# A change to a kernel

A Trainium2 kernel in raw Bass. Each change is traced through the code before it is run; then its result is given, and at the end why.

## The inputs

From the reference program:

~~~python
D_MODEL = 2048
BATCH = 1
SEQ = 256
DEPTH = 1
MLA_HEADS = 8
QK_NOPE = 128
QK_ROPE = 64
V_HEAD = 128
Q_LORA = 512
KV_LORA = 512
ROPE_THETA = 10000.0
SWA_Q_HEADS = 16
SWA_KV_HEADS = 2
SWA_GROUP = SWA_Q_HEADS // SWA_KV_HEADS
SWA_HEAD_DIM = 64
WINDOW = 128
BLOCK = 128
REL_BUCKETS = 32
REL_MAX_DIST = 128
MLP_HIDDEN = 4 * D_MODEL
EPS = 1e-6
MLA_WIDTH = MLA_HEADS * V_HEAD
SWA_WIDTH = SWA_Q_HEADS * SWA_HEAD_DIM
MIX_WIDTH = MLA_WIDTH + SWA_WIDTH
SWA_KV_WIDTH = SWA_KV_HEADS * SWA_HEAD_DIM
IN_WIDTH = Q_LORA + KV_LORA + QK_ROPE + SWA_WIDTH + 2 * SWA_KV_WIDTH
IN_SPLIT_POINTS = (
    Q_LORA,
    Q_LORA + KV_LORA,
    Q_LORA + KV_LORA + QK_ROPE,
    Q_LORA + KV_LORA + QK_ROPE + SWA_WIDTH,
    Q_LORA + KV_LORA + QK_ROPE + SWA_WIDTH + SWA_KV_WIDTH,
)
N_MEM = 256
D_MIX = D_MODEL
D_DELTA = D_MIX // 2
D_CONV = D_MIX - D_DELTA
DN_HEADS = 8
DN_HEAD_DIM = D_DELTA // DN_HEADS
DN_CONV_W = 4
DN_CHUNK = 64
CF_CONV_W = 31
XA_HEADS = 4
def setup_inputs(seed=0):
    out = dict(first_inputs(seed))
    for name, value in second_inputs(seed + 1).items():
        if name != "x":
            out[name + "_2"] = value
    return out
def setup_inputs(seed=0):
    import zlib
    import numpy as np
    out = dict(_drawn_inputs(seed))
    spreads = {}
    factors = {'q_a_norm': 6.762,
     'kv_a_norm': 4.733,
     'sinks': 5.742,
     'norm_mix_g_2': 3.559,
     'dn_norm_g_2': 8.0,
     'cf_dw_b_2': 3.141,
     'cf_ln_g_2': 19.651,
     'cf_ln_b_2': 19.602,
     'norm_xa_g_2': 8.0,
     'norm_mem_g_2': 8.0,
     'norm_mlp_g_2': 12.626,
     'norm_final_g_2': 8.004}
    for name, (base, spread) in spreads.items():
        noise = np.random.default_rng([zlib.crc32(name.encode()), seed]).standard_normal(out[name].shape)
        drawn = base * np.exp(spread * noise) if base else spread * noise
        out[name] = __import__('jax').numpy.asarray(drawn.astype(out[name].dtype))
    for name, factor in factors.items():
        out[name] = (out[name] * factor).astype(out[name].dtype)
    return out
~~~

## The kernel

This version passes the check below. Parts that the changes do not touch are left out, as marked.

~~~python
from contextlib import ExitStack
import numpy as np
import concourse.bass as bass
from concourse import mybir
P = 128
F32 = mybir.dt.float32
F32R = mybir.dt.float32r
BF16 = mybir.dt.bfloat16
I32 = mybir.dt.int32
ALU = mybir.AluOpType
ACT = mybir.ActivationFunctionType
AX = mybir.AxisListType.X
ADD, SUB, MUL, MAX, MIN = ALU.add, ALU.subtract, ALU.mult, ALU.max, ALU.min
# ... lines 14 to 29 left out
def constants():
# ... lines 31 to 34 left out
    parts = [
        ("ident", (i == j) * 1.0),
# ... lines 37 to 51 left out
    parts.append(("ident32", (i % 32 == j[:, 0:32]) * 1.0))
# ... lines 53 to 55 left out
    at, cols = 0, []
# ... lines 57 to 63 left out
        self.engine, self.passed = engine, {}
    def wait_ge(self, name, sem, value):
        if self.passed.get(name, 0) < value:
            self.passed[name] = value
            self.engine.wait_ge(sem, value)
# ... lines 69 to 78 left out
    def up(self, sig, *key, by=1, frees=None):
        n = self.count[sig] = self.count.get(sig, 0) + by
        self.value[(sig, *key)] = n
        for use in () if frees is None else frees if isinstance(frees, (list, tuple)) else (frees,):
            self.emptied.setdefault(use.n, {})[sig] = n
        return (self.sems and self.sems[sig]), by
# ... lines 85 to 90 left out
    def at(self, sig, *key):
        if self.counted is None:
            return sig, None, 0
        return sig, self.sems[sig], self.counted.value[(sig, *key)]
# ... lines 95 to 102 left out
        self.bank, self.n, self.before = bank, n, before
# ... lines 104 to 114 left out
class Memory:
    def __init__(self, nc, A, out):
        base = -(-nc.sbuf_base // 64) * 64
        at = [base]
# ... lines 119 to 153 left out
        self.ps = [nc.alloc_psum_tensor(f"ps{i}", [P, 512], F32) for i in range(8)]
# ... lines 155 to 187 left out
        self.S = arena("S", [P, 2, 2, 2, 2, P], 59904)
# ... lines 189 to 215 left out
        self.E0 = arena("E0", [P, 8, P], 17408)
# ... lines 217 to 249 left out
    def bank(self, use):
        return self.ps[use.bank][:, :]
# ... lines 252 to 263 left out
    def turned(self, nm, part, kt):
        if nm in ("ln_c0", "ln_c1"):
            return self.CT[:, part, 4 * int(nm[-1]) + kt, :]
        return (self.HT if nm in ("lnm1", "lnmix") else self.XT)[:, part, kt, :]
    def moving(self, key, part, kt):
        if key[0] == "q":
            return self.CT[:, part, kt, :]
        if key[:2] == "kv":
            return self.CT[:, part, 4 + kt, :]
        if key[:3] in ("m1d", "m2d"):
            return self.hidden(key[:2], part, int(key[3]) % 2, kt)
        return (self.HT if key in ("mix", "w_out_2", "xo") or key[:3] == "m1u" else self.XT)[:, part, kt, :]
    def hidden(self, tag, part, b, kt):
        return (self.XT if tag == "m1" else self.HT)[:, part, 8 * b + kt, :]
# ... lines 278 to 281 left out
    def hidden_pair(self, tag, part, b, k):
        X = self.XT if tag == "m1" else self.HT
        return X[:, part, 8 * b + k:8 * b + k + 2, :].rearrange("p a t -> p (a t)")
TILES = (slice(0, 64), slice(64, P))
QUARTERS = tuple(slice(32 * n, 32 * n + 32) for n in range(4))
def small_blocks(t, part=0):
    return t[:, 2 * part:2 * part + 2, :].rearrange("p a (e c) -> p (a e) c", e=4)
def blocks(t, part=0):
    return t[:, 4 * part:4 * part + 4, :].rearrange("p a (e c) -> p (a e) c", e=2)
# ... lines 291 to 304 left out
class Half:
    def __init__(self, **kw):
        self.key, self.i, self.k2, self.w, self.first, self.end, self.acc = (
            kw[n] for n in ("key", "i", "k2", "w", "first", "end", "acc"))
class Plan:
# ... lines 310 to 316 left out
    def do(self, name, *args):
        self.steps.append((name, args))
# ... lines 319 to 322 left out
    def bank(self):
        i, before = self.empty.pop(0)
        self.uses += 1
        return Use(i, self.uses, before)
    def free(self, use):
        self.empty.append((use.bank, use.n))
    def banks(self, n):
        got = []
        for _ in range(n):
            got.append(self.bank())
            self.free(got[-1])
        return got
    def sum_bank(self, gs, tb):
        i, before = self.sums[gs][tb]
# ... lines 337 to 348 left out
    def add(self, key, W, kts, chunks, segs=None):
# ... lines 350 to 353 left out
        for ci, ka, kb in segs:
            first = ci not in begun
            begun[ci] = begun.get(ci, 0) + kb - ka
            full.append((ci, ka, kb, first, begun[ci] == nk))
# ... lines 358 to 372 left out
    def product(self, key, evict, rows_ready, by_block=None):
        chunks, segs = self.next_product(key)
        gset, acc = {}, {}
        for seg in segs:
            ci, ka, kb, first, last_seg = seg
            c0, w = chunks[ci]
            if first:
# ... lines 380 to 383 left out
            for k2 in range(ka, kb - 4 if ends else kb, 2):
# ... lines 385 to 389 left out
                self.do("half", Half(key=key, i=i, k2=k2, w=w, first=first and k2 == ka, end=end, acc=acc[ci]))
# ... lines 391 to 401 left out
    def product_turned(self, key, evict, rows_ready):
        chunks, segs = self.next_product(key)
        for ci, ka, kb, _, _ in segs:
# ... lines 405 to 411 left out
            for k2 in range(ka, kb, 2):
# ... lines 413 to 418 left out
                self.do("half_turned", Half(key=key, i=i, k2=k2, w=w, first=k2 == ka, end=end, acc=own))
# ... lines 420 to 446 left out
def plan_all(A):
# ... lines 448 to 835 left out
        def silu(g4):
            p.do("cln_scale", g4)
            yield
            p.do("cln_affine", g4)
            yield
            yield from sigmoid("cln", g4)
            yield
            p.do("cln_mul", g4)
            yield
        yield from rr(silu(0), chain(one_step(), silu(1)))
        while not p.had("xs free"):
            yield
        p.do("cln_high", 0)
        yield
        p.do("cln_low", 0)
        p.do("cln_high", 1)
        for kt in range(8, 12):
            p.now("mixed", kt)
        yield
        p.do("cln_low", 1)
        for kt in range(12, 16):
            p.now("mixed", kt)
        yield
    def gen_delta():
        for b in range(2):
            yield
            p.do("d_steps", b, *p.banks(2))
            yield
            p.do("d_mask", b)
            yield
            p.do("d_exp", b)
            yield
            p.do("d_rows", b, *p.banks(2))
            yield
            for hb in range(2):
                p.do("d_pairs", b, hb, *p.banks(2 if b else 3))
                yield
            while b == 1 and not p.had("out summed", 0):
                yield
            p.do("d_blocks", b)
# ... lines 876 to 888 stand in the diff
                p.do("d_seen", *p.banks(2))
                yield
            p.do("d_new", b, *p.banks(2))
            p.now("values")
            yield
            p.do("d_cross", b, *p.banks(2))
            yield
            p.do("d_fix", b, *p.banks(2))
            yield
            got = []
            for hb in range(2):
                got += p.banks(1)
                got.append(p.bank())
                if b == 0:
                    p.free(got[-1])
            p.do("d_out", b, *got)
            if b == 1:
                p.now("xs free")
                yield
                p.do("d_state", got[1], got[3])
                p.free(got[1])
                p.free(got[3])
            p.bg.append(gen_o(b))
    def gen_o(b):
        yield
        p.do("o_square", b)
        yield
        p.do("o_sum", b)
        p.now("out summed", b)
        yield
        while not p.had("levels", 1):
            yield
        p.do("o_rsqrt", b)
        yield
        p.do("o_newton", b)
        yield
        p.do("o_scale", b)
        yield
        for i in range(2):
            while not p.had("z", i, b):
# ... lines 929 to 939 left out
    def gen_z():
# ... lines 941 to 949 left out
        while not p.had("turned", 1, 2):
# ... lines 951 to 1054 left out
def tensor_program(pe, on, m, M, plan):
    up, at, freed = M.up, M.at, M.freed
    ident = m.cst("ident")
# ... lines 1058 to 1071 left out
    def first_gain(b):
# ... lines 1073 to 1077 left out
        pe.transpose(bk[:, 0:16], m.GRA[:, :], ident[0:16, 0:16]).then_inc(*up("prep.t", "gain0"))
    @named
    def half(x):
        for kk in range(2):
            kt = x.k2 + kk
            wh, wl = (t[:, x.i % NR, kk * x.w:(kk + 1) * x.w] for t in (m.WH, m.WL))
            start, stop = x.first and kk == 0, x.end and kk == 1
            for tb in range(2):
                o = m.bank(x.acc[tb])[:, 0:x.w]
                xh, xl = (m.moving(x.key, part, kt)[:, tb * P:(tb + 1) * P] for part in range(2))
# ... lines 1088 to 1099 left out
    def half_block(key, i, k0, w, tb, acc):
        o = m.bank(acc)[:, 0:w]
        for kt in range(k0, k0 + 4):
            r, kk = i + (kt - k0) // 2, kt % 2
            wh, wl = (t[:, r % NR, kk * w:(kk + 1) * w] for t in (m.WH, m.WL))
            xh, xl = (m.moving(key, part, kt)[:, tb * P:(tb + 1) * P] for part in range(2))
# ... lines 1106 to 1112 left out
    def half_turned(x):
        XX = m.HT if x.key[:2] == "m1" else m.XT
        for n in range(4):
            o = m.bank(x.acc[n])
            for kk in range(2):
# ... lines 1118 to 1120 left out
                start, stop = x.first and kk == 0, x.end and kk == 1
# ... lines 1122 to 1147 left out
    def norm_turn(nm, c, pr, b):
# ... lines 1149 to 1155 left out
        for q in range(2):
            for tb in range(2):
                o = (2 * pr + q) * P
                t = pe.transpose(bk[:, q * 256 + tb * P:q * 256 + (tb + 1) * P], m.normed(nm, tb, c)[:, o:o + P],
                                 ident)
        t.then_inc(*up(nm + ".t", c, pr))
    @named
    def columns(b):
# ... lines 1164 to 1167 left out
        pe.transpose(bk[:, 0:112], m.GR[:, :], ident[0:112, 0:112])
        on.wait_ge(*at("ld_rows2"))
        pe.transpose(bk[:, 112:208], m.GR2[0:96, 0, :], ident[0:96, 0:96])
        pe.transpose(bk[:, 208:332], m.GR2[0:124, 1, :], ident[0:124, 0:124])
        pe.transpose(bk[:, 332:456], m.GR2[0:124, 2, :], ident[0:124, 0:124]).then_inc(*up("prep.t", "columns"))
    @named
    def bias_rest(b):
# ... lines 1175 to 1177 left out
        pe.transpose(m.bank(b)[:, 0:3], m.GR3[0:3, :], ident[0:3, 0:3]).then_inc(*up("prep.t", "col2"))
# ... lines 1179 to 1192 left out
    def bias(k, g2, b):
        bk = m.bank(b)
        on.wait_ge(*at("bias.a", "turned", k, g2))
# ... lines 1196 to 1198 left out
        for g in range(8):
            for part in range(3):
                t = pe.matmul(bk[:, g * 64:(g + 1) * 64], m.OHT[:, g2, g * P:(g + 1) * P], m.RBB[:, part, :],
                              start=part == 0, stop=part == 2)
        t.then_inc(*up("bias.t", "bias", k, g2))
    @named
    def krope_turn(b):
# ... lines 1206 to 1209 left out
        for tb in range(2):
            t = pe.transpose(bk[:, tb * P:(tb + 1) * P], m.KZ[:, tb, :], ident)
        t.then_inc(*up("rope.t", "k"))
    @named
    def swa_keys(b):
# ... lines 1215 to 1218 left out
        for g in range(2):
            for tb in range(2):
                t = pe.transpose(bk[:, g * 256 + tb * P:g * 256 + (tb + 1) * P],
                                 m.KD[:, tb, g, :, :].rearrange("p a d -> p (a d)"), ident)
        t.then_inc(*up("swa.t", "keys"))
    @named
    def swa_queries(pr, b):
# ... lines 1226 to 1231 left out
        for i in range(2):
            for tb in range(2):
                c = 64 + 128 * (2 * pr + i)
                t = pe.transpose(bk[:, i * 256 + tb * P:i * 256 + (tb + 1) * P], m.PS[:, tb, c:c + 128], ident)
# ... lines 1236 to 1254 left out
    def swa_turn(par, hg, *bs):
        sb = m.S[:, par, :, :, :, :]
        on.wait_ge(*at(f"swa{par}.v", "divided", hg))
        for tb, b in enumerate(bs):
            for s in freed(b):
                on.wait_ge(*s)
            for i in range(4):
                t = pe.transpose(m.bank(b)[:, i * P:(i + 1) * P], sb[:, i % 2, i // 2, tb, :], ident)
            t.then_inc(*up(f"swa{par}.t", "turn", hg, tb))
    @named
    def swa_value(par, hg, b):
        bk, g = m.bank(b), hg // 2
        on.wait_ge(*at(f"swa{par}.a", "turned", hg))
        on.wait_ge(*at(f"swa{par}.v", "turned", hg))
# ... lines 1269 to 1279 left out
    def mla_turn(h, hq, b0, b1):
# ... lines 1281 to 1286 left out
        for tb in range(2):
            pe.transpose(bk[:, tb * P:(tb + 1) * P], m.Q[:, tb, 192 * h:192 * h + 128], ident)
        on.wait_ge(*at("rope.v", hq))
        for tb in range(2):
            t = pe.transpose(bk[:, 256 + tb * P:256 + (tb + 1) * P], m.Q[:, tb, 192 * h + 64:192 * h + 192], ident)
# ... lines 1292 to 1297 left out
        for tb in range(2):
            t = pe.transpose(bk[:, tb * P:(tb + 1) * P], m.KV[:, tb, 256 * h:256 * h + 128], ident)
# ... lines 1300 to 1313 left out
    def mla_probs(h, b):
# ... lines 1315 to 1318 left out
        for j in range(3):
            t = pe.transpose(bk[:, j * P:(j + 1) * P], m.HB[h % 6]["PP"][:, j * P:(j + 1) * P], ident)
# ... lines 1321 to 1331 left out
    def gate_turn(c, *bs):
        on.wait_ge(*at("mix.v", "gated", c))
        for pr, b in enumerate(bs):
# ... lines 1335 to 1337 left out
            for i in range(2):
                for tb in range(2):
                    o = c * 512 + (2 * pr + i) * P
                    t = pe.transpose(bk[:, i * 256 + tb * P:i * 256 + (tb + 1) * P], m.GA[:, tb, o:o + P], ident)
            t.then_inc(*up("mix.t", "gated", c, pr))
    @named
    def qkv_turn(kind, c, n, *bs):
        on.wait_ge(*at("mix.a", 4 + n))
        on.wait_ge(*at("mix.v", 4 + n))
        for pr, b in enumerate(bs):
# ... lines 1348 to 1350 left out
            for i in range(2):
                for tb in range(2):
                    o = (2 * pr + i) * P
                    t = pe.transpose(bk[:, i * 256 + tb * P:i * 256 + (tb + 1) * P], m.QB[:, tb, o:o + P], ident)
            t.then_inc(*up("qkv.t", "turn", n, pr))
    @named
    def v_turn(c, n, *bs):
        on.wait_ge(*at("qkv.v", "mul", n))
        for tb, b in enumerate(bs):
            for s in freed(b):
                on.wait_ge(*s)
            for i in range(4):
                t = pe.transpose(m.bank(b)[:, i * P:(i + 1) * P], m.QA[n % 2][:, i, tb * P:(tb + 1) * P], ident)
# ... lines 1364 to 1396 left out
    DT, AT, QK, MI, MT, BT, KB0, TV = m.XS
    bts = (BT, DT)
    def rows_of(sig, key, cols, b, bs):
        for hb, use in enumerate(bs):
            for s in freed(use):
                on.wait_ge(*s)
            for i in range(4):
                h = 4 * hb + i
                t = pe.transpose(m.bank(use)[:, i * P:(i + 1) * P], cols[:, b, h:h + 1].to_broadcast([P, P]), ident)
            t.then_inc(*up(sig, key, b, hb))
    @named
    def d_steps(b, *bs):
        on.wait_ge(*at("gates.v", "gc"))
        rows_of("delta.t", "steps", m.small2("gc", 8), b, bs)
    @named
    def d_rows(b, *bs):
        on.wait_ge(*at("gates.v", "beta"))
        rows_of("delta.t", "rows", m.small2("be", 8), b, bs)
    @named
    def d_pairs(b, hb, b0, b1, b2=None):
        lo, hi = b * P, (b + 1) * P
        for c in range(2):
            on.wait_ge(*at("qkv.v", "k", c))
        for s in freed(b0):
            on.wait_ge(*s)
        for i in range(4):
            k = m.KTn[:, 4 * hb + i, lo:hi]
            t = pe.matmul(m.bank(b0)[:, i * P:(i + 1) * P], k, k, start=True, stop=True)
        t.then_inc(*up("delta.t", "kk", b, hb))
        for c in range(2):
            on.wait_ge(*at("qkv.v", "q", c))
        for s in freed(b1):
            on.wait_ge(*s)
        for i in range(4):
            h = 4 * hb + i
            t = pe.matmul(m.bank(b1)[:, i * P:(i + 1) * P], m.KTn[:, h, lo:hi], m.QTn[:, h, lo:hi],
                          start=True, stop=True)
        t.then_inc(*up("delta.t", "qk", b, hb))
        if b:
            return
        for s in freed(b2):
            on.wait_ge(*s)
        for i in range(4):
            t = pe.transpose(m.bank(b2)[:, i * P:(i + 1) * P], m.KTn[:, 4 * hb + i, lo:hi], ident)
        t.then_inc(*up("delta.t", "kt", b, hb))
    def on_tiles(name, b, li, use, left, right):
        tiles, w = (TILES, 64) if li == 5 else (QUARTERS, 32)
        for s in freed(use):
            on.wait_ge(*s)
        for h in range(8):
            for r in tiles:
# ... lines 1448 to 1473 stand in the diff
            on.wait_ge(*at("delta.a", "state", hb))
            for s in freed(use):
                on.wait_ge(*s)
            for i in range(4):
                h = 4 * hb + i
                t = pe.matmul(m.bank(use)[:, i * P:(i + 1) * P], m.KTn[:, h, P:2 * P], m.QTn[:, h, 0:P],
                              start=True, stop=True)
            t.then_inc(*up("delta.t", "seen", hb))
    @named
    def d_new(b, *bs):
        on.wait_ge(*at("delta.v", "vb", b))
        for hb, use in enumerate(bs):
            on.wait_ge(*at("delta.v", "inverse", b))
            if b == 1:
                on.wait_ge(*at("delta.v", "seen", hb))
            for s in freed(use):
                on.wait_ge(*s)
            for i in range(4):
                h = 4 * hb + i
                t = pe.matmul(m.bank(use)[:, i * P:(i + 1) * P], TV[:, h, :], m.VT[:, b, h, :], start=True, stop=True)
            t.then_inc(*up("delta.t", "new", b, hb))
    @named
    def d_cross(b, *bs):
        on.wait_ge(*at("delta.v", "level", b, 6))
        for hb, use in enumerate(bs):
            on.wait_ge(*at("delta.a", "new", b, hb))
            for s in freed(use):
                on.wait_ge(*s)
            for i in range(4):
                h = 4 * hb + i
                t = pe.matmul(m.bank(use)[:, i * P:(i + 1) * P], BT[:, h, :], DT[:, h, :], start=True, stop=True)
            t.then_inc(*up("delta.t", "cross", b, hb))
    @named
    def d_fix(b, *bs):
        for hb, use in enumerate(bs):
            on.wait_ge(*at("delta.a", "cross", b, hb))
            for s in freed(use):
                on.wait_ge(*s)
            for i in range(4):
                h = 4 * hb + i
                t = pe.matmul(m.bank(use)[:, i * P:(i + 1) * P], TV[:, h, :], m.E0[:, h, :], start=True, stop=True)
# ... lines 1515 to 1541 left out
    def o_turn(pr, b):
# ... lines 1543 to 1547 left out
        for i in range(2):
            for tb in range(2):
                t = pe.transpose(bk[:, i * 256 + tb * P:i * 256 + (tb + 1) * P], m.VT[:, tb, 2 * pr + i, :], ident)
        t.then_inc(*up("turn_o.t", pr))
    @named
    def xk_turn(pr, b):
# ... lines 1554 to 1557 left out
        for i in range(2):
            for mb in range(2):
                c = (2 * pr + i) * P
                t = pe.transpose(bk[:, i * 256 + mb * P:i * 256 + (mb + 1) * P], m.XKB[:, mb, c:c + P], ident)
        t.then_inc(*up("xattn.t", "keys", pr))
    @named
    def x_turn(h, *bs):
# ... lines 1565 to 1567 left out
        for pr, b in enumerate(bs):
# ... lines 1569 to 1571 left out
            for i in range(2):
                for tb in range(2):
                    c = (2 * pr + i) * P
                    t = pe.transpose(bk[:, i * 256 + tb * P:i * 256 + (tb + 1) * P], m.QX[:, u, tb, c:c + P], ident)
# ... lines 1576 to 1593 left out
    def x_probs(h, b):
# ... lines 1595 to 1598 left out
        for mb in range(2):
            for tb in range(2):
                t = pe.transpose(bk[:, mb * 256 + tb * P:mb * 256 + (tb + 1) * P], v[:, tb, mb * P:(mb + 1) * P], ident)
# ... lines 1602 to 1621 left out
def scalar_program(act, on, m, M, plan):
    up, at, last, freed, dma = M.up, M.at, M.last, M.freed, M.dma
# ... lines 1624 to 1630 left out
    def square_sum(sig, src, dst):
        if squares[0]:
            on.wait_ge(*squares[0])
        act.activation(m.JK[:, 0:src.shape[-1]], src, ACT.Square, accum_out=dst).then_inc(*up(sig))
# ... lines 1635 to 1662 left out
    def norm_turn(nm, c, pr, b):
# ... lines 1664 to 1666 left out
        for kt in (k0, k0 + 1):
            act.activation(m.turned(nm, 0, kt), bk[:, (kt - k0) * 256:(kt - k0 + 1) * 256], ACT.Copy,
# ... lines 1669 to 1671 left out
    def first_rows(pr):
        on.wait_ge(*at(*first_sig(pr)))
        on.wait_ge(*at("prep.v", "gain0"))
        for kt in (2 * pr, 2 * pr + 1):
            act.activation(m.turned("ln1", 0, kt), m.XTR[:, kt, :], ACT.Copy, scale=m.g1("attn_norm", kt)).then_inc(
                *up("ln1.a", "high", kt))
    @named
    def first_squares(c):
# ... lines 1680 to 1683 left out
        dst = m.SQ[c % 2] if c else m.SQS
        act.activation(flat(dst[:, :, :]), flat(m.XTR[:, 4 * c:4 * c + 4, :]), ACT.Square).then_inc(*up("ln1.a", "square", c))
    @named
    def mem_rows(pr):
# ... lines 1688 to 1690 left out
        for kt in (2 * pr, 2 * pr + 1):
            act.activation(m.turned("lnmem", 0, kt), m.MEMT[:, kt, :], ACT.Copy, scale=m.g1("norm_mem_g_2", kt)
# ... lines 1693 to 1728 left out
    def onehot_turn(k, *bs):
        if k:
            on.wait_ge(*at("bias.t", "bias", k - 1, 1))
        for g2, b in enumerate(bs):
            on.wait_ge(*at("bias.t", "turn", k, g2))
            act.activation(m.OHT[:, g2, :], m.bank(b).bitcast(BF16), ACT.Copy).then_inc(
                *up("bias.a", "turned", k, g2, frees=b))
# ... lines 1736 to 1779 left out
    def swa_exp(par, hg, part):
# ... lines 1781 to 1784 left out
        if part == 0:
            act.activation(es, ms, ACT.Exp).then_inc(*up(st + ".a"))
        for i in range(4 * part, 4 * part + 4):
# ... lines 1788 to 1790 left out
    def swa_turn(par, hg, b0, b1):
# ... lines 1792 to 1795 left out
        for i in range(2):
            act.activation(m.PTS[par][i][:, :, 0, :],
                           m.bank(b0)[:, 256 * i:256 * i + 256].rearrange("p (h q) -> p h q", h=2), ACT.Copy).then_inc(
                *up(st + ".a", "turned", hg))
# ... lines 1800 to 1809 left out
    def ev_tok(key, c0, w, acc, i):
        kind, c = key[:-1], int(key[-1])
        nm, dst = ("ln_c0", m.Q) if kind == "q" else ("ln_c1", m.KV)
# ... lines 1813 to 1817 left out
        act.activation(dst[:, 0, c0:c0 + w], m.bank(acc[0])[:, 0:w], ACT.Copy, scale=m.small(nm + ".rs", 2)[:, 0:1]
# ... lines 1819 to 1855 left out
    def ev_up(tag, n, e, ci, own, i):
        for j in range(4):
# ... lines 1858 to 1860 left out
            act.activation(m.XL[tag][:, n % 2, j, :], m.bank(own[j])[:, 256:512], ACT.Copy).then_inc(
                *up(f"hid{tag}.a", "part", n, j))
# ... lines 1863 to 1920 left out
    def gate_turn(c, *bs):
        on.wait_ge(*at("mix.v", "pad"))
        for pr, b in enumerate(bs):
            ct = 4 * c + 2 * pr
            on.wait_ge(*at("mix.t", "gated", c, pr))
            act.activation(m.CP[:, ct:ct + 2, 30:286], m.bank(b).rearrange("p (c t) -> p c t", c=2), ACT.Copy).then_inc(
                *up("mix.a", "turned", c, pr, frees=b))
    @named
    def conv_tap(k, j, g):
# ... lines 1930 to 1937 left out
        on.wait_ge(*at("mix.a", "turned", 1, 1))
# ... lines 1939 to 1944 left out
    def qkv_turn(kind, c, n, *bs):
        on.wait_ge(*at("mix.v", "pad2"))
        for pr, b in enumerate(bs):
# ... lines 1948 to 1950 left out
            act.activation(m.QC[:, 2 * pr:2 * pr + 2, 3:259], m.bank(b).rearrange("p (c t) -> p c t", c=2), ACT.Copy
                           ).then_inc(*up("qkv.a", "turned", n, frees=b))
    @named
    def qkv_tap(kind, c, n, j):
        if j:
            return
        on.wait_ge(*at("qkv.a", "turned", n))
# ... lines 1958 to 2066 left out
        xs_free()
        act.activation(m.HT[:, 0, 8 + 4 * c:12 + 4 * c, :], m.LNA[:, 4 * c:4 * c + 4, :], ACT.Copy).then_inc(
            *up("cln.a", "high", c))
    @named
    def ev_spill(name, ci, c0, w, acc, i):
        on.wait_ge(*at("gemm.t", i))
        if (name, ci) != ("kx", 0):
            on.wait_ge(*(at("st_" + name, ci - 1) if ci else at("st_kx", 3)))
        for v in (2, 3):
            on.wait_ge(*at("qkv.v", "scaled", v))
        on.wait_ge(*at("qkv.v", "mul", 5))
        act.activation(m.KVS[:, 0, :], m.bank(acc[0]), ACT.Copy, scale=m.small("lnmem.rs", 2)[:, 0:1]).then_inc(
            *up("evkvx.a", name, ci, frees=acc[0]))
    DT, AT, QK, MI, MT, BT, KB0, TV = m.XS
    def heads(t, hb):
        return t[:, 4 * hb:4 * hb + 4, :].rearrange("p h c -> p (h c)")
    def delta_prev():
        on.wait_ge(*at("gemm.t", "end", "mix"))
        on.wait_ge(*at("gates.v", "end"))
        for n in range(4):
            on.wait_ge(*at("qkv.v", "scaled", n))
        on.wait_ge(*at("qkv.v", "mul", 5))
        for c in range(2):
            on.wait_ge(*at("qkv.a", "v", c))
            on.wait_ge(*at("qkv.t", "v", c, 1))
    @named
    def d_exp(b):
        on.wait_ge(*at("delta.v", "masked", b))
        act.activation(DT[:, :, :], DT[:, :, :], ACT.Exp).then_inc(*up("delta.a", "exp", b))
    @named
    def d_pairs(b, hb, b0, b1, b2=None):
        if b:
            return
        on.wait_ge(*at("delta.t", "kt", b, hb))
        delta_prev()
        act.activation(heads(KB0, hb), m.bank(b2), ACT.Copy).then_inc(*up("delta.a", "kb", b, hb, frees=b2))
    @named
    def d_blocks(b):
        on.wait_ge(*at("delta.v", "pairs", b))
        for r in QUARTERS:
# ... lines 2107 to 2126 stand in the diff
        for hb, use in enumerate(bs):
            on.wait_ge(*at("delta.t", "new", b, hb))
            act.activation(heads(DT, hb), m.bank(use), ACT.Copy).then_inc(*up("delta.a", "new", b, hb, frees=use))
    @named
    def d_cross(b, *bs):
        for hb, use in enumerate(bs):
            on.wait_ge(*at("delta.t", "cross", b, hb))
            act.activation(heads(m.E0, hb), m.bank(use), ACT.Copy).then_inc(
                *up("delta.a", "cross", b, hb, frees=use))
    @named
    def d_out(b, *bs):
        for hb in range(2):
            on.wait_ge(*at("delta.t", "out", b, hb))
            act.activation(m.VT[:, b, 4 * hb:4 * hb + 4, :].rearrange("p h c -> p (h c)"), m.bank(bs[2 * hb]), ACT.Copy
                           ).then_inc(*up("delta.a", "out", b, hb, frees=bs[2 * hb]))
            if b == 0:
                on.wait_ge(*at("delta.t", "state", b, hb))
                act.activation(m.QTn[:, 4 * hb:4 * hb + 4, 0:P],
                               m.bank(bs[2 * hb + 1]).rearrange("p (h c) -> p h c", h=4), ACT.Copy).then_inc(
                    *up("delta.a", "state", hb, frees=bs[2 * hb + 1]))
    @named
    def o_square(b):
        if b == 0:
            for hb in range(2):
                on.wait_ge(*at("delta.a", "out", 0, hb))
        else:
            for hb in range(2):
                on.wait_ge(*at("delta.v", "state", hb))
        on.wait_ge(*at("delta.t", "fix", b, 1))
        act.activation(m.E0[:, :, :], m.VT[:, b, :, :], ACT.Square).then_inc(*up(f"out{b}.a", "square"))
    @named
    def o_rsqrt(b):
        ss, lv, rs = (m.small(f"out{b}.{n}", 8) for n in ("ss", "lv", "rs"))
        on.wait_ge(*at(f"out{b}.v", "sum"))
        rsqrt(f"out{b}.a", rs, ss, lv, 1.0 / P)
        M.note(f"out{b}.a", "rs")
    @named
    def o_turn(pr, b):
        on.wait_ge(*at("turn_o.t", pr))
        xs_free()
# ... lines 2167 to 2273 left out
def vector_program(dve, on, m, M, plan):
    up, at, last = M.up, M.at, M.last
# ... lines 2276 to 2298 left out
    def split_first(kk):
# ... lines 2300 to 2303 left out
        dve.tensor_tensor(m.WL[:, 0, cs], m.Wt[:, 0, cs], m.WH[:, 0, cs].bitcast(F32), SUB).then_inc(
            *up("wsplit.v", 0, kk))
    @named
    def split(i, w):
# ... lines 2308 to 2312 left out
        dve.tensor_tensor(m.WL[:, i % NR, 0:2 * w], m.Wt[:, slot % NW, h * 2 * w:(h + 1) * 2 * w],
                          m.WH[:, i % NR, 0:2 * w].bitcast(F32), SUB).then_inc(*up("wsplit.v", i))
    @named
    def norm_turn(nm, c, pr, b):
# ... lines 2317 to 2319 left out
        for kt in (k0, k0 + 1):
            dve.scalar_tensor_tensor(m.turned(nm, 1, kt), bk[:, (kt - k0) * 256:(kt - k0 + 1) * 256],
                                     m.g1(GAIN[nm], kt), m.turned(nm, 0, kt).bitcast(F32), MUL, SUB).then_inc(
                *up(nm + ".v", "done", kt, frees=b))
    @named
    def first_rows(pr):
        for kt in (2 * pr, 2 * pr + 1):
            on.wait_ge(*at("ln1.a", "high", kt))
            dve.scalar_tensor_tensor(m.turned("ln1", 1, kt), m.XTR[:, kt, :], m.g1("attn_norm", kt),
                                     m.turned("ln1", 0, kt).bitcast(F32), MUL, SUB).then_inc(*up("ln1.v", "done", kt))
# ... lines 2330 to 2344 left out
    def mem_rows(pr):
        for kt in (2 * pr, 2 * pr + 1):
            on.wait_ge(*at("lnmem.a", "high", kt))
            dve.scalar_tensor_tensor(m.turned("lnmem", 1, kt), m.MEMT[:, kt, :], m.g1("norm_mem_g_2", kt),
                                     m.turned("lnmem", 0, kt).bitcast(F32), MUL, SUB).then_inc(*up("lnmem.v", "done", kt))
# ... lines 2350 to 2391 left out
    def bias_parts():
# ... lines 2393 to 2396 left out
        dve.tensor_copy(m.IDB[:, :], m.cst("ident")).then_inc(*up("prep.v", "idb"))
# ... lines 2398 to 2404 left out
        dve.tensor_tensor(m.RB1[:, 0, :], m.RBP[:, :], m.RBB[:, 0, :], SUB).then_inc(*up("prep.v"))
    @named
    def bias_rest(b):
# ... lines 2408 to 2410 left out
        dve.tensor_tensor(m.RB1[:, 1, :], m.RB1[:, 0, :], m.RBB[:, 1, :], SUB).then_inc(*up("prep.v"))
# ... lines 2412 to 2437 left out
    def onehot(k):
# ... lines 2439 to 2441 left out
        dve.tensor_tensor(m.OH[:, :, :], m.CC[:, :, 0:32], m.CC[:, :, 1:33], SUB).then_inc(*up("bias.v", "onehot", k))
# ... lines 2443 to 2453 left out
    ang, turns, big, small, rest, cosine = (
        m.RT[:, i // 2, (i % 2) * 128:(i % 2) * 128 + 64].rearrange("p (b k) -> p b k", b=2) for i in range(6))
    @named
    def angle_steps():
# ... lines 2458 to 2466 left out
        dve.tensor_scalar(turns, turns, MAGIC, None, SUB).then_inc(*up(sig))
# ... lines 2468 to 2470 left out
        dve.tensor_scalar(big, big, MAGIC, 4096.0, SUB, MUL).then_inc(*up(sig))
        on.wait_ge(*last(sig))
        dve.tensor_tensor(small, turns, big, SUB).then_inc(*up(sig, "steps"))
    @named
    def angle_parts():
        sig, src = "rope0.v", ang
        for c in (C1, C2, C3):
            for part in (big, small):
                on.wait_ge(*last(sig))
                dve.scalar_tensor_tensor(rest, part, -c, src, MUL, ADD).then_inc(*up(sig))
                src = rest
# ... lines 2482 to 2523 left out
    def rope_sums(c):
# ... lines 2525 to 2528 left out
        dve.tensor_tensor(x1, t[0], t[1], SUB).then_inc(*up("rope.v"))
# ... lines 2530 to 2535 left out
    def swa_keys(b):
        on.wait_ge(*at("evwin.a", 4))
        on.wait_ge(*at("evwin.v", 4))
        for tb in range(2):
            for g in range(2):
                src = m.PS[:, tb, 1088 + 64 * g:1152 + 64 * g].unsqueeze(1).to_broadcast([P, 2, 64])
                dve.tensor_copy(m.KD[:, tb, g, :, :], src).then_inc(*up("swa.v", "keys"))
# ... lines 2543 to 2575 left out
    def swa_shift(par, hg):
# ... lines 2577 to 2584 left out
        dve.tensor_tensor(ms.rearrange("p (h b) -> p h b", b=2), sk, m3, SUB).then_inc(*up(st + ".v"))
# ... lines 2586 to 2597 left out
    def swa_turn(par, hg, b0, b1):
# ... lines 2599 to 2603 left out
        for i in range(2):
            bv = m.bank(b1)[:, 256 * i:256 * i + 256].rearrange("p (h q) -> p h q", h=2)
            for j, mk in ((1, "gt"), (2, "le")):
                dve.tensor_tensor(m.PTS[par][i][:, :, j, :], bv, m.cst(mk).unsqueeze(1).to_broadcast([P, 2, P]), MUL
                                  ).then_inc(*up(st + ".v", "turned", hg, frees=b1))
    @named
    def swa_value(par, hg, b):
# ... lines 2611 to 2613 left out
        dve.tensor_tensor(flat(m.XT[:, 1, kt:kt + 2, :]), m.bank(b), flat(m.XT[:, 0, kt:kt + 2, :]).bitcast(F32), SUB
                          ).then_inc(*up(st + ".v", "y", hg, frees=b))
    @named
    def ev_tok(key, c0, w, acc, i):
        kind, c = key[:-1], int(key[-1])
        nm, dst = ("ln_c0", m.Q) if kind == "q" else ("ln_c1", m.KV)
# ... lines 2620 to 2624 left out
        dve.tensor_scalar(dst[:, 1, c0:c0 + w], m.bank(acc[1])[:, 0:w], m.small(nm + ".rs", 2)[:, 1:2], None, MUL
# ... lines 2626 to 2665 left out
    def mla_value(h, b):
# ... lines 2667 to 2669 left out
        dve.tensor_tensor(m.XT[:, 1, h, :], m.bank(b)[:, 0:256], m.XT[:, 0, h, :].bitcast(F32), SUB).then_inc(
# ... lines 2671 to 2689 left out
    def ev_up(tag, n, e, ci, own, i):
        for j in range(4):
            on.wait_ge(*at(f"hid{tag}.a", "part", n, j))
# ... lines 2693 to 2708 left out
    def hid_low(tag, u, e, ci):
        for pr in range(2):
# ... lines 2711 to 2714 left out
            dve.tensor_tensor(m.hidden_pair(tag, 1, e % 2, k), flat(m.U2[tag][:, u, 2 * pr:2 * pr + 2, :]),
                              m.hidden_pair(tag, 0, e % 2, k).bitcast(F32), SUB).then_inc(
# ... lines 2717 to 2752 left out
    def gate_min(c):
        on.wait_ge(*at("mix.a", "log", c))
        dve.scalar_tensor_tensor(m.QE2[:, :, :], m.GE[:, :, :], 0.0, m.QE2[:, :, :], MIN, SUB).then_inc(
# ... lines 2756 to 2763 left out
    def conv_first():
        cb = GCOL["cf_dw_b_2"]
        on.wait_ge(*at("mix.a", "turned", 1, 1))
        on.wait_ge(*at("lnmem.v", "done", 15))
        on.wait_ge(*at("prep.v", "columns"))
        for c in range(8):
            dve.tensor_scalar(m.AC[:, c, :], m.CP[:, c, 0:256], m.CFW[:, c:c + 1], m.COL1[:, cb + c:cb + c + 1], MUL, ADD
                              ).then_inc(*up("cconv.v", "first", c // 4))
    @named
    def conv_add(k, j, g):
        cs = slice(4 * g, 4 * g + 4)
        on.wait_ge(*(at("cconv.v", "added", k - 2) if k >= 2 else at("cconv.v", "first", g)))
# ... lines 2776 to 2799 left out
    def qkv_min(n):
        on.wait_ge(*at("qkv.a", "log", n))
        dve.scalar_tensor_tensor(qkv_exps(n), flat(m.QA[n % 2][:, :, :]), 0.0, qkv_exps(n), MIN, SUB).then_inc(
# ... lines 2803 to 2809 left out
    def qk_scale(kind, c, n):
        dst = flat((m.KTn if kind == "k" else m.QTn)[:, 4 * c:4 * c + 4, :])
        on.wait_ge(*at("qkv.a", "rsqrt", n))
        on.wait_ge(*at("lnmem.v", "done", 15))
        dve.scalar_tensor_tensor(dst, flat(m.QA[n % 2][:, :, :]), 1.0 if kind == "k" else float(128.0 ** -0.5),
# ... lines 2815 to 2852 left out
    def center(g4, b):
# ... lines 2854 to 2856 left out
        dve.tensor_tensor(m.AC[:, cs, :], m.AC[:, cs, :], mean, SUB).then_inc(*up("cln.v", "centered", g4, frees=b))
# ... lines 2858 to 2910 left out
    def cln_min(g4):
        cs = slice(4 * g4, 4 * g4 + 4)
        on.wait_ge(*at("cln.a", "log", g4))
        dve.scalar_tensor_tensor(m.LNA[:, cs, :], m.AC[:, cs, :], 0.0, m.LNA[:, cs, :], MIN, SUB).then_inc(
# ... lines 2915 to 2921 left out
    def cln_low(c):
        on.wait_ge(*at("cln.a", "high", c))
        xs_free()
        dve.tensor_tensor(m.HT[:, 1, 8 + 4 * c:12 + 4 * c, :], m.LNA[:, 4 * c:4 * c + 4, :],
                          m.HT[:, 0, 8 + 4 * c:12 + 4 * c, :].bitcast(F32), SUB).then_inc(*up("cln.v", "low", c))
# ... lines 2927 to 2936 left out
    DT, AT, QK, MI, MT, BT, KB0, TV = m.XS
    bts, dl = (BT, DT), m.small("dl", 8)
# ... lines 2939 to 2946 left out
    def mk(name, n=8):
        c = m.cst(name)
        return c.unsqueeze(1).to_broadcast([P, n, c.shape[1]])
# ... lines 2950 to 2963 left out
    def d_steps(b, *bs):
        for hb, use in enumerate(bs):
            hs = slice(4 * hb, 4 * hb + 4)
            on.wait_ge(*at("delta.t", "steps", b, hb))
            delta_prev(b)
            dve.tensor_tensor(DT[:, hs, :], h3(m.bank(use)), bc(gc[:, b, hs], 4), SUB).then_inc(
                *up("delta.v", "steps", b, frees=use))
    @named
    def d_mask(b):
        on.wait_ge(*at("delta.v", "steps", b))
        dve.tensor_tensor(DT[:, :, :], DT[:, :, :], mk("negt"), ADD).then_inc(*up("delta.v", "masked", b))
        if b == 0:
            for t in range(2):
                dve.memset(TV[TILES[t], :, TILES[1 - t]], 0.0).then_inc(*up("delta.v", "zeroed"))
    @named
    def d_rows(b, *bs):
        for hb, use in enumerate(bs):
            hs = slice(4 * hb, 4 * hb + 4)
            on.wait_ge(*at("delta.t", "rows", b, hb))
            on.wait_ge(*at("delta.a", "exp", b))
            delta_prev(b)
            dve.tensor_tensor(AT[:, hs, :], h3(m.bank(use)), DT[:, hs, :], MUL).then_inc(
                *up("delta.v", "rows", b, frees=use))
    @named
    def d_pairs(b, hb, b0, b1, b2=None):
        hs = slice(4 * hb, 4 * hb + 4)
        on.wait_ge(*at("delta.t", "kk", b, hb))
        on.wait_ge(*at("delta.v", "rows", b))
        dve.tensor_tensor(AT[:, hs, :], AT[:, hs, :], h3(m.bank(b0)), MUL).then_inc(*up("delta.v", "pairs", b, frees=b0))
        on.wait_ge(*at("delta.t", "qk", b, hb))
        on.wait_ge(*at("delta.a", "exp", b))
        dve.tensor_tensor(QK[:, hs, :], DT[:, hs, :], h3(m.bank(b1)), MUL).then_inc(
            *up("delta.v", "qk", b, hb, frees=b1))
    @named
    def d_blocks(b):
        if b == 0:
            on.wait_ge(*at("delta.a", "exp", b))
            dve.tensor_copy(dl.unsqueeze(2), DT[:, :, P - 1:P]).then_inc(*up("delta.v", "dl"))
    @named
    def d_first(b):
        on.wait_ge(*at("delta.a", "blocks", b))
        delta_prev(b)
# ... lines 3006 to 3019 stand in the diff
            to, src = blocks(to), blocks(MT, 1)
        elif LEVELS[li + 1] < 32:
            to, src = small_blocks(to), small_blocks(MI, 2)
        dve.tensor_tensor(to[:, :, :], src[:, :, :], mk(f"lev{LEVELS[li + 1]}"), MUL).then_inc(
            *up("delta.v", "level", b, li + 1))
        on.wait_ge(*at("delta.t", "left", b, li))
# ... lines 3026 to 3050 stand in the diff
            on.wait_ge(*at("delta.v", "dl"))
            dve.tensor_tensor(KB0[:, :, :], KB0[:, :, :], bc(dl), MUL).then_inc(*up("delta.v", "kd"))
        if li == 2:
            for c in range(2):
                on.wait_ge(*at("qkv.a", "v", c))
            dve.tensor_tensor(m.VT[:, b, :, :], m.VT[:, b, :, :], bc(be[:, b, :]), MUL).then_inc(*up("delta.v", "vb", b))
    @named
    def d_seen(*bs):
        for hb, use in enumerate(bs):
            on.wait_ge(*at("delta.t", "seen", hb))
            on.wait_ge(*at("delta.v", "vb", 1))
            for i in range(4):
                h = 4 * hb + i
                dve.scalar_tensor_tensor(m.VT[:, 1, h, :], m.bank(use)[:, i * P:(i + 1) * P], nbeg[:, 1, h:h + 1],
                                         m.VT[:, 1, h, :], MUL, ADD).then_inc(*up("delta.v", "seen", hb, frees=use))
    @named
    def d_fix(b, *bs):
        for hb, use in enumerate(bs):
            hs = slice(4 * hb, 4 * hb + 4)
            on.wait_ge(*at("delta.t", "fix", b, hb))
            on.wait_ge(*at("delta.a", "new", b, hb))
            dve.tensor_tensor(DT[:, hs, :], DT[:, hs, :], h3(m.bank(use)), SUB).then_inc(
                *up("delta.v", "fixed", b, hb, frees=use))
    @named
    def d_state(*bs):
        for hb, use in enumerate(bs):
            on.wait_ge(*at("delta.t", "state", 1, hb))
            on.wait_ge(*at("delta.a", "out", 1, hb))
            for i in range(4):
                h = 4 * hb + i
                dve.scalar_tensor_tensor(m.VT[:, 1, h, :], m.bank(use)[:, i * P:(i + 1) * P], eg[:, 1, h:h + 1],
                                         m.VT[:, 1, h, :], MUL, ADD).then_inc(*up("delta.v", "state", hb, frees=use))
    @named
    def o_sum(b):
        on.wait_ge(*at(f"out{b}.a", "square"))
        dve.tensor_reduce(m.small(f"out{b}.ss", 8), m.E0[:, :, :], AX, ADD).then_inc(*up(f"out{b}.v", "sum"))
    @named
    def o_newton(b):
        ss, lv, rs = (m.small(f"out{b}.{n}", 8) for n in ("ss", "lv", "rs"))
# ... lines 3090 to 3103 left out
    def o_turn(pr, b):
# ... lines 3105 to 3107 left out
        dve.scalar_tensor_tensor(lo, m.bank(b), m.COL2[:, 2:3], hi.bitcast(F32), MUL, SUB).then_inc(
            *up("turn_o.v", "done", pr, frees=b))
    @named
    def z_min(b, i):
        o = m.ZT[:, i, :]
        on.wait_ge(*at("silu_z.a", "log", b, i))
        dve.scalar_tensor_tensor(o, m.Z[i][:, b, :], 0.0, o, MIN, SUB).then_inc(*up("silu_z.v", "min", b, i))
# ... lines 3115 to 3120 left out
    def xk_turn(pr, b):
# ... lines 3122 to 3125 left out
        dve.tensor_tensor(flat(m.XKL[:, kts, :]), m.bank(b), flat(m.XKT[:, kts, :]).bitcast(F32), SUB).then_inc(
            *up("xattn.v", "keys", pr, frees=b))
    @named
    def x_turn(h, *bs):
# ... lines 3130 to 3133 left out
        for pr, b in enumerate(bs):
            ks = slice(2 * pr, 2 * pr + 2)
            on.wait_ge(*at("xattn.a", "queries", h, pr))
            dve.tensor_tensor(flat(m.queries_low(h)[:, ks, :]), m.bank(b), flat(m.QXT[:, u, ks, :]).bitcast(F32), SUB
                              ).then_inc(*up("xattn.v", "queries", h, pr, frees=b))
    @named
    def x_split(h):
# ... lines 3141 to 3143 left out
        dve.tensor_tensor(flat(m.XVL[:, :, :]), flat(m.XV[:, h % 2, :, :]), flat(m.XVH[:, :, :]).bitcast(F32), SUB
                          ).then_inc(*up("xattn.v", "values", h))
    @named
    def x_probs(h, b):
        on.wait_ge(*at("xattn.a", "probs", h))
        dve.tensor_tensor(flat(m.PXL[:, h % 2, :, :]), m.bank(b), flat(m.PXT[:, h % 2, :, :]).bitcast(F32), SUB
# ... lines 3150 to 3176 left out
    def x_value(h, *bs):
        for pr, b in enumerate(bs):
# ... lines 3179 to 3181 left out
            dve.tensor_tensor(flat(m.HT[:, 1, kt:kt + 2, :]), m.bank(b), flat(m.HT[:, 0, kt:kt + 2, :]).bitcast(F32), SUB
# ... lines 3183 to 3210 left out
def sync_program(sp, on, m, M, plan):
    at, dma = M.at, M.dma
# ... lines 3213 to 3223 left out
    def begin():
# ... lines 3225 to 3229 left out
        for slot in range(NW):
            dst, src = weights(slot)
            for h in range(slot == 0, 2):
                sp.dma_start(dst[:, 2 * h:2 * h + 2, :], src[:, 2 * h:2 * h + 2, :]).then_inc(*dma(f"wfirst{slot}{h}"))
# ... lines 3234 to 3237 left out
    def load(slot):
        dst, src = weights(slot)
        on.wait_ge(*at("wsplit.v", 2 * (slot - NW) + 1))
        sp.dma_start(dst, src).then_inc(*dma(f"wload{slot % NW}", slot))
# ... lines 3242 to 3359 left out
~~~

## The check

Each version is built for the chip and then run in the instruction-level simulator with its race detector on. The run must end, and the outputs must be finite and agree with the reference within bounds. A version can fail by a data race, a semaphore race, a deadlock, NaN or inf, wrong values, a read of memory that it has not written, or a refusal by the build. The simulator fills memory that was never written with NaN and refuses most reads of bytes that still belong to an earlier tile.

## Change 1, to the kernel above

~~~diff
--- before.py
+++ after.py
@@ -876,13 +876,11 @@
             p.do("d_first", b)
             yield
             yield
-            p.do("d_lev2", b, *p.banks(1))
             p.now("levels", b)
-            yield
             for li in range(1, 6):
                 p.do("d_left", b, li, *p.banks(1))
                 yield
-                p.do("d_right", b, li, *p.banks(2 if li < 5 else 1))
+                p.do("d_right", b, li, *p.banks(1))
                 p.now("turned", b, li)
                 yield
             if b == 1:
@@ -1448,26 +1446,19 @@
                 done = pe.matmul(m.bank(use)[r, w * h:w * h + w], left(r, h), right(r, h), start=True, stop=True)
         done.then_inc(*up("delta.t", name, b, li))
     @named
-    def d_lev2(b, use):
-        on.wait_ge(*at("delta.v", "first", b))
-        on_tiles("plain", b, 0, use, lambda r, h: small_blocks(MT)[r, h, :], lambda r, h: ident[r, r])
-    @named
     def d_left(b, li, use):
         part = blocks if li == 5 else small_blocks
         on.wait_ge(*at("delta.v", "level", b, li))
-        on.wait_ge(*(at("delta.v", "plain", b) if li == 5 else at("delta.a", "plain", b, li - 1)))
+        on.wait_ge(*at("delta.a" if 1 < li < 5 else "delta.v", "plain", b, li - 1))
         on_tiles("left", b, li, use, lambda r, h: part(bts[li % 2])[r, h, :], lambda r, h: part(MI)[r, h, :])
     @named
-    def d_right(b, li, turned, plain=None):
-        part = blocks if li == 5 else small_blocks
+    def d_right(b, li, use):
         on.wait_ge(*at("delta.v", "factor", b, li))
-        if li == 5:
-            on.wait_ge(*at("delta.v", "turned", b))
+        on.wait_ge(*at("delta.v", "turned", b, li - 1))
+        if li < 5:
+            on_tiles("plain", b, li, use, lambda r, h: small_blocks(MT)[r, h, :], lambda r, h: small_blocks(m.E0)[r, h, :])
         else:
-            on.wait_ge(*(at("delta.a", "turned", b, li - 1) if li > 1 else at("delta.v", "first", b)))
-        if plain:
-            on_tiles("plain", b, li, plain, lambda r, h: part(MT)[r, h, :], lambda r, h: part(m.E0)[r, h, :])
-        on_tiles("turned", b, li, turned, lambda r, h: part(m.E0)[r, h, :], lambda r, h: part(MT)[r, h, :])
+            on_tiles("turned", b, li, use, lambda r, h: blocks(m.E0)[r, h, :], lambda r, h: blocks(MT)[r, h, :])
     @named
     def d_seen(*bs):
         for hb, use in enumerate(bs):
@@ -2107,20 +2098,13 @@
             act.activation(small_blocks(MI, 2)[r, :, :], AT[r, :, r], ACT.Copy).then_inc(*up("delta.a", "blocks", b))
         for r in TILES:
             act.activation(blocks(MT, 1)[r, :, :], AT[r, :, r], ACT.Copy).then_inc(*up("delta.a", "wide blocks", b))
-    def tile_copy(dst, name, b, li, use):
-        on.wait_ge(*at("delta.t", name, b, li))
-        act.activation(dst[:, 0:2, :].rearrange("p a c -> p (a c)"), m.bank(use)[:, 0:256], ACT.Copy).then_inc(
-            *up("delta.a", name, b, li, frees=use))
-    @named
-    def d_lev2(b, use):
-        tile_copy(MI, "plain", b, 0, use)
-    @named
-    def d_right(b, li, turned, plain=None):
+    @named
+    def d_right(b, li, use):
         if li >= 4:
             return
-        on.wait_ge(*at("delta.t", "left", b, li))
-        tile_copy(MI, "plain", b, li, plain)
-        tile_copy(MT, "turned", b, li, turned)
+        on.wait_ge(*at("delta.t", "plain", b, li))
+        act.activation(MI[:, 0:2, :].rearrange("p a c -> p (a c)"), m.bank(use)[:, 0:256], ACT.Copy).then_inc(
+            *up("delta.a", "plain", b, li, frees=use))
     @named
     def d_new(b, *bs):
         on.wait_ge(*at("delta.t", "left", b, 5))
@@ -3006,14 +2990,16 @@
         dve.tensor_tensor(small_blocks(BT), small_blocks(MI, 2), mk("lev1"), MUL).then_inc(
             *up("delta.v", "level", b, 0))
         on.wait_ge(*at("delta.v", "level", b, 0))
-        dve.tensor_tensor(small_blocks(MT), mk("ident32"), small_blocks(BT), SUB).then_inc(*up("delta.v", "first", b))
+        dve.tensor_tensor(small_blocks(MT), mk("ident32"), small_blocks(BT), SUB).then_inc(*up("delta.v", "turned", b, 0))
+        on.wait_ge(*at("delta.v", "turned", b, 0))
+        dve.transpose(quarter(MI, 0), quarter(MT, 0)).then_inc(*up("delta.v", "plain", b, 0))
         on.wait_ge(*at("delta.v", "qk", b, 1))
         if b == 0:
             on.wait_ge(*at("delta.v", "dl"))
         dve.tensor_tensor(small_blocks(DT), small_blocks(MI, 2), mk("lev2"), MUL).then_inc(*up("delta.v", "level", b, 1))
     @named
     def d_left(b, li, use):
-        on.wait_ge(*(at("delta.v", "first", b) if li == 1 else at("delta.t", "left", b, li - 1)))
+        on.wait_ge(*(at("delta.v", "turned", b, 0) if li == 1 else at("delta.t", "left", b, li - 1)))
         to, src = bts[(li + 1) % 2], AT
         if LEVELS[li + 1] == 32:
             on.wait_ge(*at("delta.a", "wide blocks", b))
@@ -3026,25 +3012,31 @@
         part, w, own = (blocks, 64, "ident64") if li == 5 else (small_blocks, 32, "ident32")
         dve.tensor_tensor(part(m.E0), mk(own), m.bank(use)[:, 0:8 * w].rearrange("p (h c) -> p h c", h=8), SUB).then_inc(
             *up("delta.v", "factor", b, li, frees=use))
-    def widen(dst, use):
-        ps = m.bank(use)[:, 0:256].rearrange("p (h c) -> p h c", h=8)
+    def quarter(t, n):
+        return t[:, 2 * n:2 * n + 2, :].rearrange("p a c -> p (a c)")
+    def widen(dst, src):
+        ps = src.rearrange("p (h c) -> p h c", h=8)
         own = m.cst("own32").rearrange("p (e c) -> p e c", e=2)
         return dve.tensor_tensor(blocks(dst).rearrange("p h (e c) -> p h e c", e=2),
                                  ps.unsqueeze(2).to_broadcast([P, 8, 2, 32]),
                                  own.unsqueeze(1).to_broadcast([P, 8, 2, 32]), MUL)
     @named
-    def d_right(b, li, turned, plain=None):
+    def d_right(b, li, use):
+        if li < 4:
+            on.wait_ge(*at("delta.t", "plain", b, li))
+            dve.transpose(quarter(MT, 0), m.bank(use)[:, 0:256]).then_inc(*up("delta.v", "turned", b, li, frees=use))
         if li == 4:
             on.wait_ge(*at("delta.t", "plain", b, 4))
-            widen(MI, plain).then_inc(*up("delta.v", "plain", b, frees=plain))
-            on.wait_ge(*at("delta.t", "turned", b, 4))
-            widen(MT, turned).then_inc(*up("delta.v", "turned", b, frees=turned))
+            widen(MI, m.bank(use)[:, 0:256]).then_inc(*up("delta.v", "plain", b, 4))
+            dve.transpose(quarter(MI, 3), m.bank(use)[:, 0:256]).then_inc(*up("delta.v", "small turned", b, frees=use))
+            on.wait_ge(*at("delta.v", "small turned", b))
+            widen(MT, quarter(MI, 3)).then_inc(*up("delta.v", "turned", b, 4))
         if li == 5:
             on.wait_ge(*at("delta.v", "zeroed"))
             on.wait_ge(*at("delta.t", "turned", b, 5))
             for r in TILES:
-                dve.tensor_copy(TV[r, :, r], m.bank(turned)[r, :].rearrange("p (h c) -> p h c", h=8)).then_inc(
-                    *up("delta.v", "inverse", b, frees=turned))
+                dve.tensor_copy(TV[r, :, r], m.bank(use)[r, :].rearrange("p (h c) -> p h c", h=8)).then_inc(
+                    *up("delta.v", "inverse", b, frees=use))
         if li == 1 and b == 0:
             for hb in range(2):
                 on.wait_ge(*at("delta.a", "kb", 0, hb))
~~~

### Trace

1. The diff, in order.
- Plan: `d_lev2` and its bank go, with one `yield`. `d_right` always takes one bank.
- PE: `d_lev2` goes. `d_left` waits on `"plain", b, li - 1`, on `delta.v` for li 1 and 5 and on `delta.a` for 2 to 4. `d_right` issues only "plain" for li<5 and only "turned" for li=5.
- ACT: `tile_copy` and `d_lev2` go. `d_right` copies bank columns 0:256 into `MI[:, 0:2, :]` for li 1..3.
- DVE `d_first`: key "first" becomes ("turned", b, 0), and a new `dve.transpose(quarter(MI, 0), quarter(MT, 0))` raises ("plain", b, 0).
- DVE `d_left`: the li=1 wait is renamed.
- DVE `d_right`: li<4 transposes the PSUM bank into MT quarter 0. li=4 widens to MI, transposes into `quarter(MI, 3)` and widens that into MT. li=5 is renamed only.

2. Algebra. A matmul gives lhsT.T @ rhs. The removed turned product was E0.T @ MT, and the plain one is MT.T @ E0, so turned = plain.T per head block. Bank layout: `m.bank(use)[r, w * h:w * h + w]` with w=32, so head h sits at columns 32h of row quarter r. By the Trainium skill's VectorE page, the DVE transpose handles 32×32 blocks independently. A [128, 256] operand therefore gives each (quarter, head) block transposed in place. The values match.

3. `d_first`. The old `d_lev2` computed MT.T @ ident, which is the same as the new transpose. Its read of MT follows `on.wait_ge(*at("delta.v", "turned", b, 0))`, which is needed because the DRAIN does not protect a same-engine read after write. `quarter(MI, 0)` is a-indices 0:2. The `small_blocks(MI, 2)` that ACT fills is 4:6. There is no overlap.

4. Does that MI write at b=1 overtake PE's reads from b=0? The last reader is PE left (0, 5), on `blocks(MI)`. DVE waits `delta.t` "left", 0, 5 in its own `d_left` before the factor write, and that precedes `d_first(1)` on the queue. MT's last reader is "turned" (0, 5), which DVE waits for before `TV`. Both close.

5. Names waited on by PE.
- li=1: left waits `delta.v` plain 0, raised in `d_first`. Right waits `delta.v` turned 0.
- li=2: left waits `delta.a` plain 1, raised by ACT. Right waits `delta.v` turned 1, raised by the DVE transpose.
- li=4: left waits `delta.a` plain 3, right turned 3.
- li=5: left waits `delta.v` plain 4, right turned 4, both raised in the li=4 branch.
Every key has a producer earlier in the plan. The one left wait on "first" is renamed, and no cycle appears.

6. MI hazards. ACT overwrites MI at li after `delta.t` "plain", li. PE issued left li earlier, and matmuls complete in program order, so that read is over. DVE's widen at li=4 follows `delta.t` plain 4, which follows left 4, which waited ACT's plain 3. The write-after-write pair is ordered through PE. ACT's li=1 write follows PE left 1, which waited DVE's plain 0.

7. MT hazards. The li transpose writes MT after PE plain li, the only PE reader. At li=4, `widen(MI, ...)` touches a-indices 0:4 and `quarter(MI, 3)` is 6:8, clear of `small_blocks(MI, 2)`. The second widen waits on "small turned". MT's wide part, 4:8, is untouched. E0's factor write at li+1 waits left li+1, issued after plain li.

8. Bank release. At li<4 both ACT and DVE pass `frees=use`. `self.emptied.setdefault(use.n, {})[sig] = n` keeps one value per signal, and PE loops over `freed(use)`. PE reuse therefore waits for both readers, though the body of `freed` is left out. At li=4 only the later transpose frees the bank, and the widen before it raises an earlier value of the same in-order engine.

9. Operands. The sources are `m.bank(use)[:, 0:256]` (F32) and SBUF slices from partition 0. The transpose has one PSUM input, and both dims divide by 32. The element type of `m.XS` is declared in left-out lines. `quarter` is defined below `d_first` but is resolved when the step is called. One fewer bank is drawn per product, so bank space does not grow.

10. Do the two readers of the one bank at li 1..3 meet? ACT: `on.wait_ge(*at("delta.t", "plain", b, li))`, then an activation reading `m.bank(use)[:, 0:256]`. DVE: the same `on.wait_ge(*at("delta.t", "plain", b, li))`, then `dve.transpose(quarter(MT, 0), m.bank(use)[:, 0:256])`. For b=0, li=1 both are released by one increment and read all four quadrants of one bank. Neither waits for the other: ACT has no `delta.v` wait there, and DVE has no `delta.a` plain wait. This repeats for li 2 and 3 and for b=1, six times. The Trainium skill's PSUM page says that any two engines on one bank and quadrant at once collide, ScalarE read against VectorE read included, and that the readers can then take wrong data.

11. Did the earlier form keep engines apart? `tile_copy` read both banks on ACT alone for li<4, and DVE alone read at li=4. Elsewhere in print, `swa_turn` gives b0 to ACT and b1 to DVE, `ev_tok` gives acc[0] to one and acc[1] to the other, and `x_probs` on DVE waits `xattn.a` "probs" before it reads. The removed second bank took that separation with it. Step 8's release table orders only the next PE write, not these two reads.

12. The li=4 and li=5 branches read PSUM on DVE alone, and ACT returns at `if li >= 4`. No collision arises there.

13. Weighing. Algebra, keys, MI/MT/E0 reuse and bank release all close. What stays open is step 10: an unordered ACT and DVE read of one PSUM bank, released by the same semaphore value, so overlap is expected on every schedule where both engines are idle. Two reads alone are not a value hazard in memory terms, so a detector that counts only writes would let it through. By the chip's stated rule it is a bank conflict. The forecast is a bank conflict first met at b=0, li=1, with real doubt over whether a read-read pair is reported.

Verdict before the run: it fails with a data race (chance of passing: 48 in 100).

### Result

The version failed with a data race.

~~~text
PsumBankConflict: PSUM bank conflict (core 0): DVE READ(ps6) and the earlier Activation READ(ps6) both use PSUM bank 6, partitions 0-31, and nothing orders them: the earlier instruction is Activation instruction #1016 and engine DVE is only synchronized with Activation instructions through #1015.
Prior Instruction I-3205 : ACT Activation wait:S[delta_t]>=12 out=[dt.float32@XS3_157_set:[[1024, 128], [1, 256]]] in=[dt.float32@ps6_set:[[512, 128], [1, 256]], 0, 1, 0] func=ActivationFunctionType.Copy  update:S[delta_a]++1
Current Instruction I-7818 : DVE StreamTranspose wait:S[delta_t]>=12 out=[dt.float32@XS4_158_set:[[1024, 128], [1, 256]]] in=[dt.float32@ps6_set:[[512, 128], [1, 256]]]  update:S[delta_v]++1
~~~

## Trying a fix

Step 10 found this: Activation instruction #1016 (I-3205) and the DVE transpose I-7818 both wait only `delta_t` >= 12, then read `ps6`; DVE knows Activation through #1015. DVE must also wait for ACT's "plain", which the next left product already needs first.

~~~diff
--- before.py
+++ after.py
@@ -3025,4 +3025,5 @@
         if li < 4:
             on.wait_ge(*at("delta.t", "plain", b, li))
+            on.wait_ge(*at("delta.a", "plain", b, li))
             dve.transpose(quarter(MT, 0), m.bank(use)[:, 0:256]).then_inc(*up("delta.v", "turned", b, li, frees=use))
         if li == 4:
~~~

The added wait orders DVE's read after ACT's copy for levels 1 to 3 and both values of `b`; level 4 reads on DVE alone. ACT's copy waits only for PE in the same step, so no cycle arises. No count or buffer changes. The remaining risk is a second fault that the bank conflict hid, likely in how the transpose accepts its operands or in left-out lines; the printed reuse chains close. Chance of passing: 86 in 100.

The patched version passed the check.

The pass confirms that one wait orders the two reads for `li` 1 to 3 and that no hidden fault showed; the patched version was not run on a chip. It cures the fault and keeps the whole change, giving up only the overlap of ACT's copy with DVE's transpose. ACT's `d_right` could instead wait for DVE's "turned"; that is untried. The forecast's left-out-line risk was a guess.

## Why change 1 failed

The deciding rule, from the message and the Trainium skill's PSUM page alike: two engines on one bank and quadrant must be ordered, two reads included.

Before the change, ACT's `tile_copy` alone read both banks for `li` below 4.

A chip could be harmed too, where the two reads overlap: the page measured ScalarE-read with VectorE-read raising `PSUM_COLLISION`, mostly with wrong data. This kernel on a chip: not run.

The trace in hindsight. The forecast was right. Step 10 decided it, and its count of six holds (three `li` times two `b`).

Step 9 is false in "One fewer bank is drawn per product": `li` 5 drew one bank before and after; the saving is one each for `li` 1 to 4, plus the one of `d_lev2`.

Step 11 is false in "The removed second bank took that separation with it": `tile_copy` read both banks on ACT, so a single reading engine kept them safe, and the new DVE read ended that.

Step 8 rested on the left-out body of `freed`, and step 9 left the element type of `m.XS` open; the patched version's pass shows no fault from either. The result settles step 13's doubt whether a read-read pair is reported; it is.

To carry over. When a change gives a second engine its own read of a PSUM bank, check that the two reads are ordered, in either direction. A shared wait on the producing matmul does not order the two, and two engines' reads of one bank and quadrant collide when they overlap.
